# A change to a kernel

A Trainium2 kernel in raw Bass. Each change is traced through the code before it is run; then its result is given, and at the end why.

## The inputs

From the reference program:

~~~python
D_MODEL = 1024
BATCH = 1
SEQ = 256
DEPTH = 2
N_MIXERS = 3
CHUNK = 128
Q_BLOCK = 128
NORM_EPS = 1e-6
MEM_TOKENS = 256
MEM_HEADS = 4
MEM_HEAD_DIM = 128
MEM_WIDTH = MEM_HEADS * MEM_HEAD_DIM
GM_GROUPS = 8
GM_GROUP_DIM = 128
GM_WIDTH = GM_GROUPS * GM_GROUP_DIM
MLA_HEADS = 8
MLA_NOPE = 128
MLA_ROPE = 64
MLA_V = 128
MLA_Q_LORA = 768
MLA_KV_LORA = 256
ROPE_THETA = 10000.0
ML_HEADS = 4
ML_DV = 256
ML_DK = 128
CONV_K = 4
FF_DENSE = 2816
N_EXPERTS = 8
TOP_K = 2
FF_EXPERT = 1792
kernel_name = 'hybrid_gmlp_mla_mlstm_memory_moe_trunk'
~~~

The reference program's inputs, by name, type and shape:

~~~text
x: float32 [1, 256, 1024]
mem: float32 [1, 256, 1024]
positions: int32 [1, 256]
attn_norm: float32 [2, 1024]
mem_norm: float32 [2, 1024]
w_mem_kv: float32 [2, 1024, 1024]
ffn_norm: float32 [2, 1024]
final_norm: float32 [1024]
gm_w_in: float32 [1, 1024, 2560]
gm_v_norm: float32 [1, 1024]
gm_w_s: float32 [1, 8, 128, 128]
gm_b_s: float32 [1, 8, 128]
gm_w_out: float32 [1, 1536, 1024]
mla_w_in: float32 [1, 1024, 1600]
mla_q_norm: float32 [1, 768]
mla_w_uq: float32 [1, 768, 1536]
mla_kv_norm: float32 [1, 256]
mla_w_ukv: float32 [1, 256, 2048]
mla_w_out: float32 [1, 1536, 1024]
ml_w_in: float32 [0, 1024, 3592]
ml_conv_w: float32 [0, 4, 1024]
ml_conv_b: float32 [0, 1024]
ml_gate_b: float32 [0, 8]
ml_h_norm: float32 [0, 1024]
ml_w_out: float32 [0, 1536, 1024]
ff_w_gate: float32 [1, 1024, 2816]
ff_w_up: float32 [1, 1024, 2816]
ff_w_down: float32 [1, 2816, 1024]
moe_w_router: float32 [1, 1024, 8]
moe_b_router: float32 [1, 8]
moe_w_gate: float32 [1, 8, 1024, 1792]
moe_w_up: float32 [1, 8, 1024, 1792]
moe_w_down: float32 [1, 8, 1792, 1024]
~~~

## The kernel

This version passes the check below. Parts that the changes do not touch are left out, as marked.

~~~python
import numpy as np
import concourse.bass as bass
from concourse import mybir
from contextlib import ExitStack
F32 = mybir.dt.float32
F32R = mybir.dt.float32r
I32 = mybir.dt.int32
ALU = mybir.AluOpType
ACT = mybir.ActivationFunctionType
AX = mybir.AxisListType
P = 128
D = 1024
SEQ = 256
NT = SEQ // P
# ... lines 15 to 18 left out
NG = GM // P
# ... lines 20 to 27 left out
E = 8
FE = 1792
EB = FE // P
ECH = FE // 2
EN = ECH // 2
EPS = 1e-6
# ... lines 34 to 38 left out
CAT = KD + MH
# ... lines 40 to 49 left out
    for _ in range(3):
# ... lines 51 to 55 left out
def build(nc, x, mem, positions, attn_norm, mem_norm, w_mem_kv, ffn_norm, final_norm,
# ... lines 57 to 60 left out
    def rows(w, k0, k, c0, n):
        return w[k0 * P:(k0 + k) * P, c0:c0 + n].rearrange("(k p) n -> p k n", p=P)
    units = []
    def add(w, k0, k, c0, n):
# ... lines 65 to 92 left out
    for h0, n_heads, c0, c1 in ((0, HEADS, NOPE, QK), (0, 4, 0, NOPE), (4, 4, 0, NOPE)):
# ... lines 94 to 98 left out
    U_MOE = len(units)
# ... lines 100 to 121 left out
    A_OF = numbered(("q0", 2), ("gv0", 1), ("k0", 2), ("v0", 1), ("gv1", 1), ("gu", 2), ("mix", 2),
# ... lines 123 to 131 left out
    A_FF = [A_OF["ff0"], A_OF["ff1"]]
# ... lines 133 to 135 left out
    A_RT = A_OF["router"]
# ... lines 137 to 139 left out
                    ("att1 last", 1), ("lat", 12), ("fn1", 4), ("experts", 0))
    T_X = [T_OF["x0"], T_OF["x1"]]
    T_MEM = [T_OF["mem0"], T_OF["mem1"]]
    T_WS, T_U = T_OF["ws"], T_OF["u"]
    T_FN = [T_OF["fn0"], T_OF["fn1"]]
    T_FH = [T_OF["fh0"], T_OF["fh1"]]
    T_C, T_ROPE = T_OF["c"], T_OF["rope"]
# ... lines 147 to 153 stand in the diff
    N_MEM, N_X, N_FN, N_CQ, N_CKV, N_FINAL = (0, 3), (1, 4), (2, 7), 5, 6, 8
    MEM_GROUPS = [(t, (2 * i, 2 * i + 1), SEQ) for t in range(NT) for i in range(2)]
    LAT_GROUPS = [(t, hs, n) for i in (0, 4)
                  for t, hs, n in ((0, tuple(range(i, i + 4)), P),
                                   (1, (i, i + 1), SEQ), (1, (i + 2, i + 3), SEQ))]
    class Heads:
        def __init__(self, groups, s0, t0, last_out, cat0, values):
# ... lines 161 to 167 left out
    with ctx:
        def sb(name, shape, dt=F32):
            return ctx.enter_context(nc.sbuf_tensor(name, shape, dt))
        def sem(name):
            return ctx.enter_context(nc.semaphore(name))
# ... lines 173 to 175 left out
        xT = [sb(f"xT_{s}", [P, CAT * SEQ], F32R) for s in ("hi", "lo")]
        wk = [sb(f"wk_{s}", [P, 3072], F32R) for s in ("hi", "lo")]
        sel = sb("sel", [P, NT * P], F32R)
        selT = sb("selT", [P, NT * P], F32R)
        h = sb("h", [P, NT, D])
        R1 = sb("R1", [P, 2048])
        R2 = sb("R2", [P, 2048])
        R3 = sb("R3", [P, 4096])
        GB1 = sb("GB1", [P, D])
        GB2 = sb("GB2", [P, D])
# ... lines 186 to 189 left out
        ones = sb("ones", [P, P])
# ... lines 191 to 198 left out
        ssum = sb("ssum", [P, 9, 2])
        rstd = sb("rstd", [P, 9, 2])
        vss = sb("vss", [P, NT, NG])
        vrs = sb("vrs", [P, NT, NG])
        mhalf = sb("mhalf", [P, NT * NG])
# ... lines 204 to 212 left out
        top = sb("top", [P, NT, 8])
        which = sb("which", [P, NT, 8], mybir.dt.uint32)
        half_sum = sb("half_sum", [P, NT, 2])
        ahead = sb("ahead", [P, NT, E])
        rt = sb("rt", [P, 12, NT, E])
        r1 = sb("r1", [P, 10, NT])
        rsm = sb("rsm", [P, NT * 32])
        nround = sb("nround", [P, 1], I32)
        slot_of = sb("slot_of", [P, NT, E])
# ... lines 222 to 228 left out
        A = [[ctx.enter_context(nc.psum_tensor(f"A{p}{t}", [P, 512], F32)) for t in range(2)]
             for p in range(2)]
        T = [ctx.enter_context(nc.psum_tensor(f"T{b}", [P, 512], F32)) for b in range(2)]
        S = [ctx.enter_context(nc.psum_tensor(f"S{b}", [P, 512], F32)) for b in range(2)]
# ... lines 233 to 238 left out
        t_done, s_done = sem("t_done"), sem("s_done")
        mixed_done, route_mm, scat_done = sem("mixed_done"), sem("route_mm"), sem("scat_done")
        a_free = [sem(f"a_free{i}") for i in range(2)]
        t_free = [sem(f"t_free{i}") for i in range(2)]
        s_free = [sem(f"s_free{i}") for i in range(2)]
# ... lines 244 to 250 left out
        rstd_done = sem("rstd_done")
        pool_step = sem("pool_step")
        xn_done = sem("xn_done")
        vss_done, vrs_done, vn_done = sem("vss_done"), sem("vrs_done"), sem("vn_done")
        max_done = sem("max_done")
        exp_done = sem("exp_done")
        prob_done = sem("prob_done")
# ... lines 258 to 270 stand in the diff
        xs_hi, xs_done = sem("xs_hi"), sem("xs_done")
        act_step = sem("act_step")
        dve_step = sem("dve_step")
        out_done = sem("out_done")
        block = ctx.enter_context(nc.Block())
        xTv = [a[:, :].rearrange("p (k s) -> p k s", s=SEQ) for a in xT]
        wkv = [a[:, 0:FB * SEQ].rearrange("p (k s) -> p k s", s=SEQ) for a in wk]
        xg = [a[:, 0:KD * P] for a in xT]
        hT = [a[:, KD * P:KD * P + EB * P] for a in xT]
        xs = [a[:, 0:NT * D].rearrange("p (t d) -> p t d", t=NT) for a in wk]
        ys = [a[:, NT * D:NT * D + D] for a in wk]
        xrow, yrow = R1[:, 0:D], R1[:, D:2 * D]
        xn = R1[:, :].rearrange("p (t d) -> p t d", t=NT)
        gu = xn
        lat = xn
# ... lines 286 to 290 left out
        mk = R3[:, 0:1024].rearrange("p (h s) -> p h s", h=MH)
        mv = R3[:, 1024:2048].rearrange("p (t n) -> p t n", t=NT)
        mq = R3[:, 2048:3072].rearrange("p (h s) -> p h s", h=MH)
        wsT = R3[:, 3072:4096].rearrange("p (g s) -> p g s", g=NG)
        kn = R3[:, 0:2048].rearrange("p (h s) -> p h s", h=HEADS)
        lv = R3[:, 2048:4096].rearrange("p (t n) -> p t n", t=NT)
        fhid = R3[:, 0:NT * FHALF].rearrange("p (t n) -> p t n", t=NT)
        esilu = R3[:, 0:ECH]
        ehid = R3[:, ECH:2 * ECH]
        wsr = R3[:, 0:1024].rearrange("p (g s) -> p g s", g=NG)
# ... lines 301 to 306 stand in the diff
        qr = GB1[:, :].rearrange("p (t h r) -> p t h r", t=NT, h=HEADS)
        qrT = GB2[:, :].rearrange("p (i s) -> p i s", i=4)
        tmp = R3[:, 3072:4096].rearrange("p (i t h r) -> p i t h r", i=4, t=NT, h=4)
        junk, junk_v, junk_end = R3[:, 3072:4096], R3[:, 2048:3072], R1[:, D:2 * D]
        mem_heads = [Heads(MEM_GROUPS, S_MEM[i], T_OF[f"att{i}"], last, KD, mv)
                     for i, last in enumerate((T_OF["att0"] + 7, T_OF["att1 last"]))]
        lat_heads = Heads(LAT_GROUPS, S_LAT, T_OF["lat"], T_OF["lat"] + 11, 0, lv)
# ... lines 314 to 320 left out
        def _(sp):
            def load(u, src):
# ... lines 323 to 327 left out
                if u in (U_QR, *U_UQ):
                    dst = dst.rearrange("p (k h c) -> p k h c", k=k, h=src.shape[2])
                    for kk in range(k):
                        done = raw_full if kk == k - 1 else blocks_in
                        sp.dma_start(dst[:, kk], src[:, kk]).then_inc(done[u % RAW], 16)
                else:
                    sp.dma_start(dst.rearrange("p (k n) -> p k n", n=n), src
                                 ).then_inc(raw_full[u % RAW], 16)
            sp.dma_start(GB2[0:1, :], attn_norm[0:1, :]).then_inc(gb2_first, 16)
            for half in range(2):
                cols = slice(half * 512, (half + 1) * 512)
                sp.dma_start(h[:, :, cols], x[0][:, cols].rearrange("(t p) d -> p t d", p=P)
# ... lines 340 to 354 left out
            def expert_loads(e, ve):
                for j in range(MU):
                    u = U_MOE + j
                    at, half = (u % RAW) * UNIT, UNIT // 2
                    for i in range(2):
                        sp.wait_ge(lo_done, n_pieces(u - RAW, ve) + FINE // 2 * (i + 1))
                        dst = raw[:, at + i * half:at + (i + 1) * half]
                        if j < 8:
                            w = (moe_w_gate, moe_w_up)[j // 2 % 2]
                            k0, c0 = 4 * (j % 2) + 2 * i, ECH * (j // 4)
                            src = w[0, bass.ds(e, 1), k0 * P:(k0 + 2) * P, c0:c0 + ECH]
# ... lines 366 to 368 left out
                        else:
                            c, c0 = (j - 8) // 2, (2 * (j % 2) + i) * half
                            src = moe_w_down[0, bass.ds(e, 1), c * ECH:(c + 1) * ECH, :]
                            sp.dma_start(dst, src.rearrange("e (p k) n -> p (e k n)", p=P)[:, c0:c0 + half]
                                         ).then_inc(half_full[u % RAW][i], 16)
                    if j == 5:
                        for b in range(2):
                            sp.wait_ge(s_free[b], ve + S_MOE // 2 + 1)
                        sp.dma_start(slots[bass.ds(ve, 1)].rearrange("b p d -> p (b d)"), yrow
                                     ).then_inc(y_stored, 16)
                    if j == 9:
                        sp.wait_ge(xg_in, 16 * 2 * NT)
                        sp.wait_ge(t_done, ve * PER_T + T_MOE + 2)
# ... lines 382 to 385 left out
            sp.wait_ge(route_done, 1)
# ... lines 387 to 390 left out
            for t in range(NT):
                sp.wait_ge(xn_done, XN_OF["final"] + t + 1)
                sp.dma_start(out[0, t * P:(t + 1) * P, :], xn[:, t]).then_inc(out_done, 16)
            sp.wait_ge(out_done, 16 * NT)
        @block.tensor
        def _(pe):
# ... lines 397 to 400 left out
            def t_job(j):
                if j >= 2:
                    pe.wait_ge(t_free[j % 2], 2 * (j // 2))
                return T[j % 2]
            def s_job(j):
                if j >= 2:
                    pe.wait_ge(s_free[j % 2], j // 2)
                return S[j % 2]
# ... lines 409 to 442 left out
            def heads_T(u, j, acts, late=(), between=None):
                bank = a_job(j)[0]
# ... lines 445 to 450 left out
            def transposes(j, blocks):
                bank = t_job(j)
                for i, b in enumerate(blocks):
                    last = nc.tensor.transpose(bank[:, i * P:(i + 1) * P], b, ident[:, :])
                last.then_inc(t_done, 1)
# ... lines 456 to 463 left out
            def attend(a, g, scores):
                if g + 1 < a.n:
                    t, hs, n = a.groups[g + 1]
                    bank = s_job(a.s0 + g + 1)
# ... lines 468 to 473 left out
                if g >= 1:
                    t, hs, n = a.groups[g - 1]
                    transposed(a.t_prob(g - 1))
                    bank = t_job(a.t_out(g - 1))
# ... lines 478 to 485 left out
                    last.then_inc(t_done, 1)
# ... lines 487 to 574 left out
            for hf in range(2):
                gu_units, down_units = U_FF[hf]
                j0, tj = A_FF[hf], T_FH[hf]
# ... lines 578 to 691 left out
            def logits(t, half):
                transposed(T_FN[1] + 2 * t + half)
                if t == 0 and half == 0:
                    a_job(A_RT)
                    pe.wait_ge(router_set, 1)
                for kk in range(4 * half, 4 * half + 4):
                    last = nc.tensor.matmul(A[A_RT % 2][t][:, 0:E], xnT[:, kk, t * P:(t + 1) * P], wr[:, kk, :],
# ... lines 699 to 704 stand in the diff
                      (1, 0, 2): lambda: (transposed(att.t_out(5)), turn_h(0, 1)),
                      (1, 1, 2): lambda: turn_h(1, 0),
                      (1, 1, 3): lambda: (logits(0, 0), logits(0, 1))}
            for t in range(NT):
                for c in range(2):
                    u = U_OUT[1][2][c]
                    for kk in range(4):
                        if (t, c, kk) in beside:
                            beside[t, c, kk]()
                        if t == 0:
                            split_ready(u, kk)
                        last = three(pair[c][t][:, :], [a[:, 4 + kk, t * P:(t + 1) * P] for a in xTv],
# ... lines 717 to 746 stand in the diff
                    j = tj + b
                    pe.wait_ge(t_free[j % 2], ve * PER_T + 2 * (j // 2))
                    for i in range(4):
# ... lines 750 to 760 stand in the diff
            last.then_inc(sel_turned, 1)
            def scatter(t):
                for c in range(2):
                    s = S_MOE + 2 + 2 * t + c
                    pe.wait_ge(s_free[s % 2], rounds * (PER_S // 2) + s // 2)
                    for n in range(2):
                        last = nc.tensor.matmul(S[s % 2][:, :], selT[:, t * P:(t + 1) * P],
# ... lines 768 to 770 left out
            def hidden_expert(ve, units4, j, before_second):
                pe.wait_ge(a_free[j % 2], ve * 4 + 2 * (j // 2))
                for n, u in enumerate(units4):
                    if n:
                        before_second()
                    for kk in range(4):
# ... lines 777 to 779 left out
                        for b in range(2):
                            mov = (part(hi, u, kk, b * EN, EN), part(lo, u, kk, b * EN, EN))
                            last = three(A[j % 2][b][:, 0:EN], stat, mov, k == 0, k == 7)
                    last.then_inc(used, 1)
            def hidden_T_expert(ve, c, tj):
                j = A_MOE + 2 * c + 1
                pe.wait_ge(a_free[j % 2], ve * 4 + 2 * (j // 2 + 1))
                for n, nb_ in enumerate((4, 3)):
                    j = tj + n
# ... lines 789 to 793 left out
                    last.then_inc(t_done, 1)
            def down(ve, i):
                u, c, second = U_MOE + 8 + i, i // 2, i % 2
                if i == 0:
                    for s in (S_MOE + 2, S_MOE + 3):
                        pe.wait_ge(s_free[s % 2], ve * (PER_S // 2) + s // 2)
# ... lines 800 to 810 left out
            pe.wait_ge(route_done, 1)
            rounds = pe.value_load(nround[0:1, 0:1], min_val=E, max_val=2 * E)
            t1 = T_MOE + 2
            with pe.Fori(0, rounds) as ve:
                U = U_MOE
                def gathered(b):
                    pe.wait_ge(t_free[(T_MOE + b) % 2], ve * PER_T + 2 * ((T_MOE + b) // 2 + 1))
# ... lines 818 to 840 left out
        def _(act):
            def act_copy(out, in_):
                return nc.scalar.activation(out, in_, ACT.Copy)
            def split(u, it=0, ids=None):
                n = len(bounds(u)) - 1
                if u < U_MOE:
                    act.wait_ge(raw_full[u % RAW], 16 * (u // RAW + 1))
                if u in (U_QR, *U_UQ):
                    act.wait_ge(blocks_in[u % RAW], 16 * (QL // P - 1))
                if u >= SPLIT:
                    act.wait_ge(used, it * MU + u - SPLIT + 1)
                for i in range(n) if ids is None else ids:
                    if u >= U_MOE and i % (n // 2) == 0:
                        act.wait_ge(half_full[u % RAW][i // (n // 2)],
                                    it * (16 * MU // RAW) + 16 * ((u - U_MOE) // RAW + 1))
                    act_copy(piece(hi, SPLIT, u, i), piece(raw, RAW, u, i)).then_inc(hi_done, 1)
            def square_sums(n, src, n_cols=D, c0=0, scratch=junk):
                for t in range(NT):
                    if n or t:
                        act.wait_ge(ssum_done, 2 * n + t)
                    nc.scalar.activation(scratch[:, 0:n_cols], src[:, t, c0:c0 + n_cols], ACT.Square,
                                         accum_out=ssum[:, n, t:t + 1]).then_inc(ssum_done, 1)
            def t_bank(j, n=4):
                act.wait_ge(t_done, j + 1)
                return T[j % 2][:, 0:n * P].rearrange("p (k s) -> p k s", k=n)
            def t_hi(j, out, n=4):
                act_copy(out, t_bank(j, n)).then_inc(t_free[j % 2], 1)
# ... lines 868 to 874 left out
            def attend(a, g, scale_of):
                if g + 1 < a.n:
# ... lines 877 to 879 left out
                    if g >= 1:
                        act.wait_ge(t_done, a.t_prob(g - 1) + 1)
                    for i in range(len(hs)):
                        last = nc.scalar.activation(PP[:, (g + 1) % 2, i * n:(i + 1) * n],
                                                    S[gg % 2][:, i * n:(i + 1) * n], ACT.Exp,
                                                    bias=nb[:, gg, i:i + 1], scale=scale_of(t),
                                                    accum_out=den[:, gg, i:i + 1])
                    last.then_inc(s_free[gg % 2], 1)
                if 0 <= g < a.n:
                    j = a.t_prob(g)
                    if g >= 2:
                        act.wait_ge(t_done, a.t_out(g - 2) + 1)
                    act_copy(PPT[:, g % 2, :].rearrange("p (k s) -> p k s", k=4), t_bank(j)
                             ).then_inc(t_free[j % 2], 2)
                if g >= 1:
                    t, hs, _ = a.groups[g - 1]
# ... lines 896 to 916 left out
            def gelu(u, j, dst, i):
                act.wait_ge(used, u + 1)
                for t in range(NT):
                    nc.scalar.activation(dst[:, t, i * 512:(i + 1) * 512], A[j % 2][t][:, :], ACT.Gelu,
                                         scale=scaled(N_X[0], t)).then_inc(a_free[j % 2], 1)
# ... lines 922 to 924 left out
            act.wait_ge(rstd_done, N_X[0] + 1)
# ... lines 926 to 935 left out
            act_copy(mv[:, 0, :], A[j % 2][0][:, :]).then_inc(a_free[j % 2], 1)
# ... lines 937 to 968 left out
            act.wait_ge(rstd_done, N_FN[0] + 1)
            for hf in range(2):
                gu_units, down_units = U_FF[hf]
                j0, tj = A_FF[hf], T_FH[hf]
# ... lines 973 to 975 left out
                for c in range(4):
# ... lines 977 to 982 left out
                    for t in range(NT):
                        nc.scalar.activation(fsilu[:, t, :], A[j % 2][t][:, 0:FCH], ACT.Silu,
                                             scale=scaled(N_FN[0], t)).then_inc(a_free[j % 2], 1)
# ... lines 986 to 1011 left out
            act_copy(mv[:, 0, :], A[j % 2][0][:, :]).then_inc(a_free[j % 2], 1)
            half_hi(T_X[1], wkv, 1)
            split(U_V1[1] + 2)
            act.wait_ge(rstd_done, N_X[1] + 1)
            for i, (c0, n) in enumerate(C_CHUNKS):
                j = A_C + i
                act.wait_ge(used, U_C[i] + 1)
                if c0 + n > D:
                    nc.scalar.activation(kraw[:, 0, :], A[j % 2][0][:, D - c0:n], ACT.Copy,
                                         scale=scaled(N_X[1], 0))
                    n = D - c0
                nc.scalar.activation(lat[:, 0, c0:c0 + n], A[j % 2][0][:, 0:n], ACT.Copy,
                                     scale=scaled(N_X[1], 0)).then_inc(a_free[j % 2], 1)
# ... lines 1025 to 1049 left out
            def keys_values(i):
                u, j = U_UKV[i], A_UKV + 2 * i
                act.wait_ge(used, u + 1)
                act_copy(kn[:, 4 * i:4 * i + 2, :], A[j % 2][0][:, :].rearrange("p (h s) -> p h s", h=2)
                         ).then_inc(a_free[j % 2], 1)
                j += 1
                act_copy(lv[:, 0, i * 512:(i + 1) * 512], A[j % 2][0][:, :]).then_inc(a_free[j % 2], 1)
            act.wait_ge(s_done, S_MEM[1] + 4)
            keys_values(0)
            for t in range(NT):
                act_copy(qrT[:, :, t * P:(t + 1) * P], t_bank(T_ROPE + t)
                         ).then_inc(t_free[(T_ROPE + t) % 2], 2)
            j = T_ROPE + 2
            act.wait_ge(t_done, j + 1)
            act_copy(krT[:, :, :].rearrange("p b s -> p (b s)"), T[j % 2][:, :]).then_inc(t_free[j % 2], 2)
# ... lines 1065 to 1076 left out
            def router_in(t, half):
                j = T_FN[1] + 2 * t + half
                act_copy(xnT[:, 4 * half:4 * half + 4, t * P:(t + 1) * P], t_bank(j)
                         ).then_inc(t_free[j % 2], 2)
            def half_square(t, half):
                j, n = A_OUT[1] + half, N_FN[1]
                act.wait_ge(a_free[j % 2], 2 * (j // 2) + t + 1)
                if half or t:
                    act.wait_ge(half_summed, t + half)
                if t:
# ... lines 1087 to 1093 stand in the diff
                    act.wait_ge(rstd_done, N_FN[1] + 1)
                else:
                    act.wait_ge(rstd_0, 1)
                nc.scalar.activation(xs[0][:, t, :], xn[:, t, :], ACT.Copy, scale=scaled(N_FN[1], t)
                                     ).then_inc(xs_hi, 1)
            router_in(0, 0)
# ... lines 1100 to 1115 stand in the diff
                    act.wait_ge(t_done, it * PER_T + j + 1)
                    act_copy(xg[0][:, b * 512:(b + 1) * 512], T[j % 2][:, :]).then_inc(t_free[j % 2], 1)
            def output_rows(c, ve):
                act.wait_ge(used, ve * MU + U_MOE)
                if c == 0:
                    act.wait_ge(y_stored, ve * 16 + 16)
                act_copy(yrow[:, c * 512:(c + 1) * 512], S[(S_MOE + c) % 2][:, :]
                         ).then_inc(s_free[(S_MOE + c) % 2], 1)
            def output_hi(c):
                act.wait_ge(used, rounds * MU + U_MOE)
                act_copy(ys[0][:, c * 512:(c + 1) * 512], S[(S_MOE + c) % 2][:, :]).then_inc(y_hi, 1)
            def silu(c, ve):
                act.wait_ge(used, ve * MU + U_MOE + 4 * c + 2)
                j = A_MOE + 2 * c - 1
                act.wait_ge(a_free[j % 2], ve * 4 + 2 * (j // 2 + 1))
                j = A_MOE + 2 * c
                for b in range(2):
                    nc.scalar.activation(esilu[:, b * EN:(b + 1) * EN], A[j % 2][b][:, 0:EN], ACT.Silu
                                         ).then_inc(a_free[j % 2], 1)
            def hidden_hi(c, tj, ve):
                for n, blocks in enumerate((4, 3)):
                    j, at = tj + n, (7 * c + 4 * n) * P
# ... lines 1138 to 1145 stand in the diff
                                     ).then_inc(rows_ready, 1)
            act.wait_ge(rows_ready, NT)
            act.wait_ge(sel_turned, 1)
            act_copy(selT[:, :], S[S_MOE % 2][:, 0:NT * P]).then_inc(selT_set, 1)
            act.wait_ge(route_done, 1)
            rounds = act.value_load(nround[0:1, 0:1], min_val=E, max_val=2 * E)
            U, t1 = U_MOE, T_MOE + 2
# ... lines 1153 to 1175 left out
            for t in range(NT):
                for c in range(2):
                    s = S_MOE + 2 + 2 * t + c
                    act.wait_ge(s_free[s % 2], rounds * (PER_S // 2) + s // 2 + 1)
                if t:
                    act.wait_ge(ssum_done, 2 * N_FINAL + 1)
                nc.scalar.activation(junk_end, h[:, t, :], ACT.Square,
                                     accum_out=ssum[:, N_FINAL, t:t + 1]).then_inc(ssum_done, 1)
        @block.vector
        def _(dve):
            steps = [0]
            def step(ins):
                steps[0] += 1
                ins.then_inc(dve_step, 1)
                dve.wait_ge(dve_step, steps[0])
            def split(u, it=0, ids=None):
                for i in range(len(bounds(u)) - 1) if ids is None else ids:
                    dve.wait_ge(hi_done, n_pieces(u, it) + i + 1)
                    nc.vector.tensor_tensor(piece(lo, SPLIT, u, i), piece(raw, RAW, u, i),
                                            piece(hi, SPLIT, u, i).bitcast(F32), ALU.subtract
                                            ).then_inc(lo_done, 1)
            def normalise(n, src, dst, gain):
                dve.wait_ge(rstd_done, n + 1)
                for t in range(NT):
                    nc.vector.scalar_tensor_tensor(dst[:, t, :], src[:, t, :], rstd[:, n, t:t + 1],
                                                   gain[:, :], ALU.mult, ALU.mult).then_inc(xn_done, 1)
            def times_gain(half, gain):
                cols = slice(half * 512, (half + 1) * 512)
                times_row(half, gain[:, cols])
            def times_row(half, row):
                cols = slice(half * 512, (half + 1) * 512)
# ... lines 1207 to 1209 left out
            def memory_scale(layer):
                dve.wait_ge(rstd_done, N_X[layer] + 1)
                step(nc.vector.tensor_scalar(qscale[:, layer, :], rstd[:, N_X[layer], :], MEM_SCALE, None,
                                             ALU.mult))
            def t_lo(j, out, hi_part, n=4):
                dve.wait_ge(t_free[j % 2], 2 * (j // 2) + 1)
                nc.vector.tensor_tensor(out, T[j % 2][:, 0:n * P].rearrange("p (k s) -> p k s", k=n),
                                        hi_part.bitcast(F32), ALU.subtract).then_inc(t_free[j % 2], 1)
# ... lines 1218 to 1221 left out
            def maxima(a, g, scale_of, causal):
                if g + 1 < a.n:
                    t, hs, n = a.groups[g + 1]
                    gg = a.s0 + g + 1
                    bank = S[gg % 2][:, :].rearrange("p (h s) -> p h s", h=len(hs))
# ... lines 1227 to 1232 left out
                    nc.vector.tensor_scalar(nb[:, gg, 0:len(hs)], mx[:, gg, 0:len(hs)], scale_of(t), None,
                                            ALU.mult).then_inc(max_done, 1)
                if g >= 1:
                    t, hs, _ = a.groups[g - 1]
# ... lines 1237 to 1239 left out
            def probabilities(a, g):
                if g + 1 < a.n:
                    t, hs, n = a.groups[g + 1]
                    gg = a.s0 + g + 1
                    dve.wait_ge(s_free[gg % 2], gg // 2 + 1)
                    step(nc.vector.reciprocal(rden[:, gg, 0:len(hs)], den[:, gg, 0:len(hs)]))
                    p = PP[:, (g + 1) % 2, :].rearrange("p (h s) -> p h s", h=len(hs))
                    nc.vector.tensor_tensor(p, p, rden[:, gg, 0:len(hs)].unsqueeze(2).to_broadcast(
                        [P, len(hs), n]), ALU.mult).then_inc(prob_done, 1)
# ... lines 1249 to 1256 left out
            def memory_values(layer, us):
                j = A_V[layer]
                dve.wait_ge(used, us[1] + 1)
                nc.vector.tensor_copy(mv[:, 1, :], A[j % 2][1][:, :]).then_inc(a_free[j % 2], 1)
            def add_residual(j, c0, n, u):
                dve.wait_ge(used, u + 1)
                for t in range(NT):
                    nc.vector.tensor_tensor(h[:, t, c0:c0 + n], A[j % 2][t][:, 0:n], h[:, t, c0:c0 + n],
                                            ALU.add).then_inc(a_free[j % 2], 1)
# ... lines 1266 to 1285 left out
            for i in range(2):
                j = T_WS + i
                dve.wait_ge(t_done, j + 1)
# ... lines 1289 to 1360 left out
            dve.wait_ge(rstd_done, N_FN[0] + 1)
            def rotary_angles():
# ... lines 1363 to 1369 left out
                for i, quarter in enumerate((np.pi / 2, 0.0)):
# ... lines 1371 to 1375 left out
                    src = ang
                    for c in two_pi_parts():
                        step(nc.vector.scalar_tensor_tensor(csv, turns, -c, src, ALU.mult, ALU.add))
                        src = csv
# ... lines 1380 to 1384 left out
            for hf in range(2):
                gu_units, down_units = U_FF[hf]
                j0, tj = A_FF[hf], T_FH[hf]
# ... lines 1388 to 1433 left out
            for i, (c0, n) in enumerate(C_CHUNKS):
# ... lines 1435 to 1440 left out
                nc.vector.tensor_scalar(lat[:, 1, c0:c0 + n], A[j % 2][1][:, 0:n], rstd[:, N_X[1], 1:2], None,
                                        ALU.mult).then_inc(a_free[j % 2], 1)
                split(U_C[i] + 2)
            dve.wait_ge(rstd_done, N_CKV + 1)
# ... lines 1445 to 1493 left out
            def keys_values(i):
                u, j = U_UKV[i], A_UKV + 2 * i
                dve.wait_ge(used, u + 1)
                nc.vector.tensor_copy(kn[:, 4 * i + 2:4 * i + 4, :],
                                      A[j % 2][1][:, :].rearrange("p (h s) -> p h s", h=2)
                                      ).then_inc(a_free[j % 2], 1)
                j += 1
                nc.vector.tensor_copy(lv[:, 1, i * 512:(i + 1) * 512], A[j % 2][1][:, :]
# ... lines 1502 to 1515 left out
            def add_tile(t, c):
                j = A_OUT[1] + c
                if t:
                    dve.wait_ge(used, U_OUT[1][2][c] + 1)
                else:
                    dve.wait_ge(tile_out, c + 1)
                cols = slice(c * 512, (c + 1) * 512)
                nc.vector.tensor_tensor(h[:, t, cols], A[j % 2][t][:, :], h[:, t, cols], ALU.add
                                        ).then_inc(a_free[j % 2], 1)
            def gain_tile(t, c):
                j = A_OUT[1] + c
# ... lines 1527 to 1536 stand in the diff
                j = A_RT
                if t:
                    dve.wait_ge(rstd_done, N_FN[1] + 1)
                else:
                    dve.wait_ge(rstd_0, 1)
                dve.wait_ge(route_mm, t + 1)
                nc.vector.scalar_tensor_tensor(lg[:, t, :], A[j % 2][t][:, 0:E], rstd[:, N_FN[1], t:t + 1],
                                               br[:, :], ALU.mult, ALU.add).then_inc(a_free[j % 2], 1)
                dve.wait_ge(a_free[j % 2], 2 * (j // 2) + t + 1)
                step(nc.vector.max(top[:, t, :], lg[:, t, :]))
                step(nc.vector.max_index(which[:, t, :], top[:, t, :], lg[:, t, :]))
                step(nc.vector.tensor_tensor(rt[:, 3:5, t, :], lane[:, :].unsqueeze(1).to_broadcast([P, 2, E]),
                                             which[:, t, 0:2].unsqueeze(2).to_broadcast([P, 2, E]), ALU.is_equal))
                nc.vector.tensor_tensor(mask[:, t, :], oh1[:, t, :], oh2[:, t, :], ALU.add).then_inc(mask_done, 1)
            add_tile(0, 0)
            add_tile(0, 1)
            dve.wait_ge(gb1_in, 80)
            gain_tile(0, 0)
# ... lines 1555 to 1581 stand in the diff
                    dve.wait_ge(t_free[j % 2], it * PER_T + 2 * (j // 2) + 1)
                    nc.vector.tensor_tensor(xg[1][:, cols], T[j % 2][:, :], xg[0][:, cols].bitcast(F32),
                                            ALU.subtract).then_inc(t_free[j % 2], 1)
            def output_lo(c):
                dve.wait_ge(y_hi, c + 1)
                cols = slice(c * 512, (c + 1) * 512)
                nc.vector.tensor_tensor(ys[1][:, cols], S[(S_MOE + c) % 2][:, :], ys[0][:, cols].bitcast(F32),
                                        ALU.subtract).then_inc(s_free[(S_MOE + c) % 2], 1)
            def add_rows(k, t):
                step(nc.vector.scalar_tensor_tensor(h[:, t, :], y_from[k][t], gate_row[:, k, t:t + 1],
                                                    h[:, t, :], ALU.mult, ALU.add))
            def add_outputs(t):
                for c in range(2):
                    s = S_MOE + 2 + 2 * t + c
                    dve.wait_ge(scat_done, 2 * t + c + 1)
                    cols = slice(c * 512, (c + 1) * 512)
                    nc.vector.scalar_tensor_tensor(h[:, t, cols], S[s % 2][:, :], gate_last[:, t:t + 1],
                                                   h[:, t, cols], ALU.mult, ALU.add).then_inc(s_free[s % 2], 1)
            def multiply(c, ve, t_before):
                jg, ju = A_MOE + 2 * c, A_MOE + 2 * c + 1
                dve.wait_ge(used, ve * MU + U_MOE + 4 * c + 4)
                dve.wait_ge(a_free[jg % 2], ve * 4 + 2 * (jg // 2 + 1))
                dve.wait_ge(t_done, ve * PER_T + t_before)
                for b in range(2):
                    cols = slice(b * EN, (b + 1) * EN)
                    nc.vector.tensor_tensor(ehid[:, cols], A[ju % 2][b][:, 0:EN], esilu[:, cols],
                                            ALU.mult).then_inc(a_free[ju % 2], 1)
            def hidden_lo(c, tj, ve):
                for n, blocks in enumerate((4, 3)):
                    j, at = tj + n, (7 * c + 4 * n) * P
                    dve.wait_ge(t_free[j % 2], ve * PER_T + 2 * (j // 2) + 1)
# ... lines 1613 to 1621 stand in the diff
            dve.wait_ge(rt_exp, 1)
            step(nc.vector.tensor_scalar(r1[:, 4, :], r1[:, 3, :], 1.0, None, ALU.add))
            step(nc.vector.reciprocal(r1[:, 5, :], r1[:, 4, :]))
            step(nc.vector.tensor_tensor(r1[:, 6, :], r1[:, 3, :], r1[:, 5, :], ALU.mult))
            dve.wait_ge(row_to_set, 1)
            step(nc.vector.tensor_tensor(gate_row[:, :, :], rowf[:, 1], r1[:, 5:7, :], ALU.mult))
            step(nc.vector.tensor_tensor(r1[:, 0, :], oh1[:, :, E - 1], r1[:, 5, :], ALU.mult))
            step(nc.vector.tensor_tensor(r1[:, 1, :], oh2[:, :, E - 1], r1[:, 6, :], ALU.mult))
            step(nc.vector.tensor_tensor(gate_last[:, :], r1[:, 0, :], r1[:, 1, :], ALU.add))
            dve.wait_ge(route_done, 1)
            rounds = dve.value_load(nround[0:1, 0:1], min_val=E, max_val=2 * E)
            U, t1 = U_MOE, T_MOE + 2
# ... lines 1634 to 1662 left out
            for t in range(NT):
                dve.wait_ge(rstd_done, N_FINAL + t + 1)
                nc.vector.scalar_tensor_tensor(xn[:, t, :], h[:, t, :], rstd[:, N_FINAL, t:t + 1],
                                               GB2[:, :], ALU.mult, ALU.mult).then_inc(xn_done, 1)
        @block.gpsimd
        def _(pool):
            steps = [0]
            def step(ins):
                steps[0] += 1
                ins.then_inc(pool_step, 1)
                pool.wait_ge(pool_step, steps[0])
            def gain(dst, vector, done, n=D):
                pool.dma_start(dst, vector.partition_broadcast(P)).then_inc(done, 16)
            def inverse_rms(out, sums, n_values, done, cols):
                step(nc.gpsimd.tensor_scalar(out, sums, 1.0 / n_values, EPS, ALU.mult, ALU.add))
                nc.gpsimd.tensor_tensor(out, out, mhalf[:, 0:cols], ALU.pow).then_inc(done, 1)
# ... lines 1679 to 1681 left out
            nc.gpsimd.memset(ones[:, :], 1.0).then_inc(ones_set, 1)
# ... lines 1683 to 1697 left out
            nc.gpsimd.memset(sel[:, :].bitcast(F32), 0.0).then_inc(zero_set, 1)
# ... lines 1699 to 1712 left out
            inverse_rms(vrs[:, :, :].rearrange("p t g -> p (t g)"), vss[:, :, :].rearrange("p t g -> p (t g)"),
# ... lines 1714 to 1716 left out
            norm(N_FN[0])
# ... lines 1718 to 1726 left out
            gain(GB1[:, QL:D], mla_kv_norm[0], gb1_in)
            norm(N_CQ, QL)
            norm(N_CKV, KVL)
            pool.wait_ge(t_done, T_ROPE + 2)
            gain(GB1[:, :], ffn_norm[1], gb1_in)
            pool.wait_ge(gcol_in, 16)
            pool.wait_ge(rout_in, 32)
            nc.gpsimd.tensor_tensor(wr[:, :, :], wr[:, :, :], gcol[:, :].unsqueeze(2).to_broadcast([P, KD, E]),
                                    ALU.mult).then_inc(router_set, 1)
            pool.wait_ge(t_done, T_FN[1])
            gain(GB2[:, :], final_norm, gb2_in)
            n = N_FN[1]
# ... lines 1739 to 1753 stand in the diff
            step(nc.gpsimd.tensor_scalar(r1[:, 8, 0:1], r1[:, 7, 1:2], -float(P) / E, None, ALU.mult))
            step(nc.gpsimd.tensor_scalar(slot_last[:, :], slot_of[:, :, E - 1], r1[:, 8, 0:1], None, ALU.add))
            pool.wait_ge(t_done, T_ROPE + 3)
            for t in range(NT):
                last = nc.gpsimd.tensor_scalar(sel_end[:, t * P:(t + 1) * P], iota, slot_last[:, t:t + 1], None,
                                               ALU.is_equal)
            last.then_inc(sel_done, 1)
            rowv, rowk = rt[:, 6], rt[:, 7:9]
            step(nc.gpsimd.tensor_scalar(rowv, slot_of[:, :, :], P - 0.5, float(P * (E - 1)), ALU.is_gt, ALU.mult))
            step(nc.gpsimd.tensor_tensor(rowv, rowv, slot_of[:, :, :], ALU.add))
            step(nc.gpsimd.tensor_scalar(rt[:, 5, 0, :], lane[:, :], float(P), None, ALU.mult))
            step(nc.gpsimd.tensor_tensor(rowv, rowv, rt[:, 5, 0, :].unsqueeze(1).to_broadcast([P, NT, E]), ALU.add))
            step(nc.gpsimd.tensor_tensor(rowk, oh, rowv.unsqueeze(1).to_broadcast([P, 2, NT, E]), ALU.mult))
            for n in (4, 2):
                step(nc.gpsimd.tensor_tensor(rowk[:, :, :, 0:n], rowk[:, :, :, 0:n], rowk[:, :, :, n:2 * n], ALU.add))
            step(nc.gpsimd.tensor_tensor(rowf[:, 0], rowk[:, :, :, 0], rowk[:, :, :, 1], ALU.add))
            step(nc.gpsimd.tensor_scalar(row_to[:, :, :], rowf[:, 0], float(P), None, ALU.add))
            step(nc.gpsimd.tensor_scalar(r1[:, 8, 1:2], r1[:, 7, 1:2], float(P), float(P * (E - 1)), ALU.mult, ALU.add))
            step(nc.gpsimd.tensor_scalar(row_kept[:, :, :], rowf[:, 0], r1[:, 8, 1:2], None, ALU.is_lt))
            nc.gpsimd.tensor_scalar(rowf[:, 1], rowf[:, 0], r1[:, 8, 1:2], None, ALU.is_lt).then_inc(row_to_set, 1)
# ... lines 1774 to 1781 left out
            pool.wait_ge(route_done, 1)
            rounds = pool.value_load(nround[0:1, 0:1], min_val=E, max_val=2 * E)
            pool.wait_ge(xg_in, 16 * 2 * NT)
            pool.wait_ge(y_stored, rounds * 16 + 16)
            step(nc.gpsimd.tensor_tensor(row_from[:, :, :], row_to[:, :, :], row_kept[:, :, :], ALU.mult))
# ... lines 1787 to 1812 left out
~~~

## The check

Each version is built for the chip and then run in the instruction-level simulator with its race detector on. The run must end, and the outputs must be finite and agree with the reference within bounds. A version can fail by a data race, a semaphore race, a deadlock, NaN or inf, wrong values, a read of memory that it has not written, or a refusal by the build. The simulator fills memory that was never written with NaN and refuses most reads of bytes that still belong to an earlier tile.

## Change 1, to the kernel above

~~~diff
--- before.py
+++ after.py
@@ -147,7 +147,8 @@
     T_MOE = T_OF["experts"]
     S_MEM = [0, 4]
     S_LAT = 8
-    S_MOE = 14
+    S_GATHER = 14
+    S_MOE = 16
     slots = nc.dram_tensor("slots", (BLOCKS, P, D), F32, kind="Internal").ap()
     slot_rows = slots.rearrange("b p d -> (b p) d")
     XN_OF = numbered(("x0", 4), ("mem0", 2), ("fn0", 4), ("mem1", 2), ("x1", 4), ("fn1", 4), ("final", NT))
@@ -258,13 +259,14 @@
         rope_ang, rope_cs, rope_done = sem("rope_ang"), sem("rope_cs"), sem("rope_done")
         kr_copied = sem("kr_copied")
         c_ready = sem("c_ready")
-        rt_exp_in, rt_exp = sem("rt_exp_in"), sem("rt_exp")
+        rt_exp = sem("rt_exp")
         mask_done, route_done = sem("mask_done"), sem("route_done")
         sel_done, sel_turned, selT_set = sem("sel_done"), sem("sel_turned"), sem("selT_set")
         zero_set, zero_in, row_to_set = sem("zero_set"), sem("zero_in"), sem("row_to_set")
         tile_out, half_summed, rstd_0, gcol_in = (sem("tile_out"), sem("half_summed"), sem("rstd_0"),
                                                   sem("gcol_in"))
         router_set, ahead_set = sem("router_set"), sem("ahead_set")
+        row_mm = sem("row_mm")
         rows_ready, xg_in, xrow_in = sem("rows_ready"), sem("xg_in"), sem("xrow_in")
         y_stored, y_back = sem("y_stored"), sem("y_back")
         y_hi = sem("y_hi")
@@ -301,6 +303,7 @@
         PP = R1[:, 0:1024].rearrange("p (a b) -> p a b", a=2)
         PPT = R1[:, 1024:2048].rearrange("p (a b) -> p a b", a=2)
         iota = R3[:, 3072:3072 + P]
+        xfirst = R3[:, 2 * ECH:2 * ECH + D]
         sel_end = kr[:, 0].rearrange("p t s -> p (t s)")
         rows_n = R2[:, :].rearrange("p (t d) -> p t d", t=NT)
         y_from = [[R2[:, 0:D], R2[:, D:2 * D]], [R3[:, 2 * ECH:2 * ECH + D], GB1[:, :]]]
@@ -699,6 +702,9 @@
                                             start=kk == 0, stop=kk == KD - 1)
                 if half:
                     last.then_inc(route_mm, 1)
+            def spin(n, bank):
+                for _ in range(n):
+                    nc.tensor.matmul(bank[:, :], xT[0][:, 0:P], xT[0][:, 0:512], start=True, stop=True)
             rows_4()
             pair = [A[(A_OUT[1] + c) % 2] for c in range(2)]
             beside = {(1, 0, 0): lambda: (transposed(att.t_out(4)), turn_h(0, 0)),
@@ -717,30 +723,40 @@
                                      (part(hi, u, kk, 0, 512), part(lo, u, kk, 0, 512)), False, kk == 3)
                     last.then_inc(used if t else tile_out, 1)
             logits(1, 0)
+            spin(1, S[1])
             turn_h(1, 1)
+            spin(3, S[1])
+            logits(1, 1)
             pair, total = a_job(A_RT + 1), A[A_RT % 2][0][:, E:2 * E]
             mask = rt[:, 0]
             pe.wait_ge(mask_done, 1)
             nc.tensor.matmul(pair[0][:, 0:E], tris[:, :], mask[:, 0, :], start=True, stop=True)
             nc.tensor.matmul(pair[1][:, 0:E], ones[:, :], mask[:, 0, :], start=True, stop=False)
-            nc.tensor.matmul(total, ones[:, :], mask[:, 0, :], start=True, stop=False)
-            logits(1, 1)
+            spin(5, S[1])
             pe.wait_ge(mask_done, 2)
             nc.tensor.matmul(pair[1][:, 0:E], tris[:, :], mask[:, 1, :], start=False, stop=True
                              ).then_inc(route_mm, 1)
-            nc.tensor.matmul(total, ones[:, :], mask[:, 1, :], start=False, stop=True
-                             ).then_inc(route_mm, 1)
-            def gather(tj):
-                for b in range(2):
-                    bank = t_job(tj + b)
-                    for i in range(4):
-                        d = 4 * b + i
-                        for n, (src, t) in enumerate(((xs[0], 0), (xs[1], 0), (xs[0], 1), (xs[1], 1))):
-                            if b == 0 and i == 0 and n == 3:
-                                pe.wait_ge(xs_done, NT)
-                            last = nc.tensor.matmul(bank[:, i * P:(i + 1) * P], src[:, t, d * P:(d + 1) * P],
-                                                    sel[:, t * P:(t + 1) * P], start=n == 0, stop=n == 3)
-                    last.then_inc(t_done, 1)
+            for t in range(NT):
+                last = nc.tensor.matmul(total, ones[:, :], mask[:, t, :], start=t == 0, stop=t == NT - 1)
+            last.then_inc(route_mm, 1)
+            spin(3, S[1])
+            for b in range(2):
+                bank, cols = s_job(S_GATHER + b), slice(b * 512, (b + 1) * 512)
+                for n, (src, t) in enumerate(((xs[0], 0), (xs[0], 1), (xs[1], 0), (xs[1], 1))):
+                    if b == 0 and n < 2:
+                        pe.wait_ge(xs_hi, t + 1)
+                        pe.wait_ge(sel_done, t + 1)
+                    if n == 2 and b == 0:
+                        pe.wait_ge(xs_done, 1)
+                    if n == 3:
+                        pe.wait_ge(xs_done, 2 + b)
+                    last = nc.tensor.matmul(bank[:, :], sel[:, t * P:(t + 1) * P], src[:, t, cols],
+                                            start=n == 0, stop=n == 3)
+                last.then_inc(row_mm, 1)
+            for b in range(2):
+                pe.wait_ge(s_free[(S_GATHER + b) % 2], S_GATHER // 2 + 1)
+                transposes(T_MOE + b, [xfirst[:, (4 * b + i) * P:(4 * b + i + 1) * P] for i in range(4)])
+            spin(2, A[A_RT % 2][1])
             def turn_rows(tj, ve):
                 pe.wait_ge(xrow_in, ve * 16 + 16)
                 for b in range(2):
@@ -750,11 +766,7 @@
                         last = nc.tensor.transpose(T[j % 2][:, i * P:(i + 1) * P],
                                                    xrow[:, (4 * b + i) * P:(4 * b + i + 1) * P], ident[:, :])
                     last.then_inc(t_done, 1)
-            pe.wait_ge(xs_done, 1)
-            pe.wait_ge(xs_hi, NT)
-            pe.wait_ge(sel_done, 1)
-            gather(T_MOE)
-            pe.wait_ge(sel_done, 2)
+            pe.wait_ge(sel_done, NT + 1)
             bank = s_job(S_MOE)
             for t in range(NT):
                 last = nc.tensor.transpose(bank[:, t * P:(t + 1) * P], sel_end[:, t * P:(t + 1) * P], ident[:, :])
@@ -1087,7 +1099,8 @@
                     act.wait_ge(ssum_done, 2 * n + t)
                 done = ssum_done if half else half_summed
                 nc.scalar.activation(junk[:, half * 512:(half + 1) * 512], h[:, t, half * 512:(half + 1) * 512],
-                                     ACT.Square, accum_out=half_sum[:, t, half:half + 1]).then_inc(done, 1)
+                                     ACT.Square, scale=D ** -0.5, accum_out=half_sum[:, t, half:half + 1]
+                                     ).then_inc(done, 1)
             def rows_hi(t):
                 act.wait_ge(xn_done, XN_OF["fn1"] + 2 * t + 2)
                 if t:
@@ -1100,16 +1113,18 @@
             half_square(0, 0)
             router_in(0, 1)
             half_square(0, 1)
+            split(U_MOE, 0, (0,))
             rows_hi(0)
             half_square(1, 0)
             router_in(1, 0)
-            split(U_MOE, 0, (0,))
+            split(U_MOE, 0, (1, 2))
             half_square(1, 1)
             router_in(1, 1)
             rows_hi(1)
-            split(U_MOE, 0, (1, 2, 3))
-            act.wait_ge(rt_exp_in, 1)
-            nc.scalar.activation(r1[:, 3, :], r1[:, 2, :], ACT.Exp).then_inc(rt_exp, 1)
+            split(U_MOE, 0, (3,))
+            def first_rows():
+                act.wait_ge(row_mm, 1)
+                act_copy(xfirst[:, 0:512], S[S_GATHER % 2][:, :]).then_inc(s_free[S_GATHER % 2], 1)
             def gathered_hi(tj, it):
                 for b in range(2):
                     j = tj + b
@@ -1138,8 +1153,11 @@
                     act.wait_ge(t_done, ve * PER_T + j + 1)
                     act_copy(hT[0][:, at:at + blocks * P], T[j % 2][:, 0:blocks * P]
                              ).then_inc(t_free[j % 2], 1)
+            first_rows()
             gathered_hi(T_MOE, 0)
             split(U_MOE + 1)
+            act.wait_ge(ahead_set, 1)
+            nc.scalar.activation(r1[:, 3, :], r1[:, 2, :], ACT.Exp).then_inc(rt_exp, 1)
             act.wait_ge(route_mm, NT)
             for t in range(NT):
                 nc.scalar.activation(rows_n[:, t, :], xn[:, t, :], ACT.Copy, scale=scaled(N_FN[1], t)
@@ -1527,10 +1545,10 @@
                 dve.wait_ge(a_free[j % 2], 2 * (j // 2) + t + 1)
                 cols = slice(c * 512, (c + 1) * 512)
                 nc.vector.tensor_tensor(xn[:, t, cols], h[:, t, cols], GB1[:, cols], ALU.mult).then_inc(xn_done, 1)
-            def rows_lo(t):
+            def rows_lo(t, c0, n):
                 dve.wait_ge(xs_hi, t + 1)
-                nc.vector.scalar_tensor_tensor(xs[1][:, t, :], xn[:, t, :], rstd[:, N_FN[1], t:t + 1],
-                                               xs[0][:, t, :].bitcast(F32), ALU.mult, ALU.subtract
+                nc.vector.scalar_tensor_tensor(xs[1][:, t, c0:c0 + n], xn[:, t, c0:c0 + n], rstd[:, N_FN[1], t:t + 1],
+                                               xs[0][:, t, c0:c0 + n].bitcast(F32), ALU.mult, ALU.subtract
                                                ).then_inc(xs_done, 1)
             mask, lg, oh1, oh2 = (rt[:, i] for i in (0, 1, 3, 4))
             def choose(t):
@@ -1555,27 +1573,34 @@
             gain_tile(0, 1)
             add_tile(1, 0)
             gain_tile(1, 0)
-            rows_lo(0)
-            add_tile(1, 1)
+            split(U_MOE, 0, (0,))
+            rows_lo(0, 0, D)
             dve.wait_ge(rout_in, 32)
             choose(0)
+            add_tile(1, 1)
             gain_tile(1, 1)
+            split(U_MOE, 0, (1,))
             choose(1)
+            rows_lo(1, 0, 512)
             dve.wait_ge(mask_done, NT)
             dve.wait_ge(consts, 2)
             j = A_RT + 1
             dve.wait_ge(route_mm, NT + 1)
             for t in range(NT):
-                last = nc.vector.tensor_scalar(sel[:, t * P:(t + 1) * P], iota, A[j % 2][t][:, 0:1],
-                                               mask[:, t, 0:1], ALU.is_equal, ALU.mult)
-            last.then_inc(sel_done, 1)
+                nc.vector.tensor_scalar(sel[:, t * P:(t + 1) * P], iota, A[j % 2][t][:, 0:1],
+                                        mask[:, t, 0:1], ALU.is_equal, ALU.mult).then_inc(sel_done, 1)
+            rows_lo(1, 512, 512)
             dve.wait_ge(route_mm, NT + 2)
+            step(nc.vector.tensor_reduce(r1[:, 7, 0:1], A[A_RT % 2][0][:, E:2 * E], AX.X, ALU.max))
+            step(nc.vector.tensor_scalar(r1[:, 7, 1:2], r1[:, 7, 0:1], P + 0.5, float(E), ALU.is_gt, ALU.mult))
+            nc.vector.tensor_scalar(nround[:, :], r1[:, 7, 1:2], float(E), None, ALU.add).then_inc(route_done, 1)
             for t in range(NT):
                 nc.vector.tensor_copy(ahead[:, t, :], A[j % 2][t][:, 0:E]).then_inc(a_free[j % 2], 1)
-            nc.vector.tensor_reduce(r1[:, 7, 0:1], A[A_RT % 2][0][:, E:2 * E], AX.X, ALU.max).then_inc(ahead_set, 1)
-            dve.wait_ge(ahead_set, 1)
-            nc.vector.tensor_tensor(r1[:, 2, :], top[:, :, 1], top[:, :, 0], ALU.subtract).then_inc(rt_exp_in, 1)
-            rows_lo(1)
+            dve.wait_ge(a_free[j % 2], 2 * (j // 2 + 1))
+            nc.vector.tensor_tensor(r1[:, 2, :], top[:, :, 1], top[:, :, 0], ALU.subtract).then_inc(ahead_set, 1)
+            dve.wait_ge(row_mm, 2)
+            nc.vector.tensor_copy(xfirst[:, 512:D], S[(S_GATHER + 1) % 2][:, :]
+                                  ).then_inc(s_free[(S_GATHER + 1) % 2], 1)
             def gathered_lo(tj, it, banks=(0, 1)):
                 for b in banks:
                     j, cols = tj + b, slice(b * 512, (b + 1) * 512)
@@ -1613,9 +1638,8 @@
                     nc.vector.tensor_tensor(hT[1][:, at:at + blocks * P], T[j % 2][:, 0:blocks * P],
                                             hT[0][:, at:at + blocks * P].bitcast(F32), ALU.subtract
                                             ).then_inc(t_free[j % 2], 1)
-            split(U_MOE, 0, (0,))
             gathered_lo(T_MOE, 0, (0,))
-            split(U_MOE, 0, (1, 2))
+            split(U_MOE, 0, (2,))
             gathered_lo(T_MOE, 0, (1,))
             split(U_MOE, 0, (3,))
             split(U_MOE + 1)
@@ -1739,15 +1763,15 @@
             for t in range(NT):
                 pool.wait_ge(half_summed, t + 1)
                 pool.wait_ge(ssum_done, 2 * n + t + 1)
-                step(nc.gpsimd.tensor_tensor(ssum[:, n, t:t + 1], half_sum[:, t, 0:1], half_sum[:, t, 1:2], ALU.add))
-                inverse_rms(rstd[:, n, t:t + 1], ssum[:, n, t:t + 1], D, rstd_done if t else rstd_0, 1)
+                step(nc.gpsimd.tensor_scalar(rstd[:, n, t:t + 1], half_sum[:, t, 0:1], half_sum[:, t, 1:2], EPS,
+                                             ALU.add, ALU.add))
+                nc.gpsimd.tensor_tensor(rstd[:, n, t:t + 1], rstd[:, n, t:t + 1], mhalf[:, 0:1], ALU.pow
+                                        ).then_inc(rstd_done if t else rstd_0, 1)
             nc.gpsimd.iota(iota, pattern=[[1, P]], base=0, channel_multiplier=0,
                            allow_small_or_imprecise_dtypes=True).then_inc(consts, 1)
             mask, oh = rt[:, 0], rt[:, 3:5]
             pool.wait_ge(mask_done, NT)
             pool.wait_ge(ahead_set, 1)
-            step(nc.gpsimd.tensor_scalar(r1[:, 7, 1:2], r1[:, 7, 0:1], P + 0.5, float(E), ALU.is_gt, ALU.mult))
-            nc.gpsimd.tensor_scalar(nround[:, :], r1[:, 7, 1:2], float(E), None, ALU.add).then_inc(route_done, 1)
             step(nc.gpsimd.tensor_scalar(slot_of[:, :, :], ahead[:, :, :], 1e4, None, ALU.add))
             step(nc.gpsimd.tensor_tensor(slot_of[:, :, :], slot_of[:, :, :], mask, ALU.mult))
             step(nc.gpsimd.tensor_scalar(slot_of[:, :, :], slot_of[:, :, :], -1e4, None, ALU.add))
~~~

### Trace

1. The diff, hunk by hunk.
   - `S_GATHER = 14` is new and `S_MOE` moves to 16.
   - `rt_exp_in` goes and `row_mm` is new.
   - `xfirst` is a new view, R3 columns 1792 to 2816 (`ECH` is 896).
   - `spin(n, bank)` is new: PE matmuls reading `xT[0][:, 0:512]`.
   - PE routing: `logits(1, 1)` moves before the mask sums, spins go into `S[1]` and `A[A_RT % 2][1]`, and the gather becomes row products in S jobs 14 and 15 followed by transposes T_MOE and T_MOE+1. The `sel_done` wait becomes 3.
   - ACT: `half_square` gains a scale, pieces of `split(U_MOE)` move, `first_rows` is new, and the Exp moves.
   - DVE: `rows_lo` takes columns, splits move, `sel_done` rises per tile, `nround` is computed here, and a copy goes to `xfirst[:, 512:D]`.
   - Pool: rstd by one `tensor_scalar` and a pow. The `nround` code leaves.

2. S slots: do 14 and 15 shift a wait? `s_job(14)` returns `S[0]` and waits `s_free[0]` for 7, and `s_job(15)` returns `S[1]` and waits `s_free[1]` for 7. Jobs 0 to 13 give seven frees per bank. `first_rows` makes `s_free[0]` 8 and the DVE copy makes `s_free[1]` 8. The transposes wait `S_GATHER // 2 + 1` = 8 for both. `s_job(16)` waits 8 on bank 0, which is met. Bank parities stay, and later waits are written from `S_MOE`, so two more jobs are matched by one more free per bank.

3. Spins into `S[1]`: could they overwrite scores still being read? Job 13 is the last earlier user of `S[1]`. DVE `probabilities` waits `s_free` for that group before it raises `prob_done`, and the attention output that follows precedes the spins in PE order. The next reader of `S[1]` waits `row_mm` 2, after the job 15 product, whose first matmul has `start=n == 0`. These spins do no harm.

4. Gather counts. DVE raises `xs_done` for `rows_lo(0, 0, D)` (1), `rows_lo(1, 0, 512)` (2) and `rows_lo(1, 512, 512)` (3). PE needs tile 0 low at n=2 and waits 1. At n=3 it waits `2 + b`, that is 2 for columns 0 to 512 and 3 for 512 to 1024. `sel_done` reaches 2 from the DVE loop and 3 from Pool's `last.then_inc(sel_done, 1)`, and PE waits `NT + 1` = 3 for `sel_end`. Pool's increment could count as one of the first two only if it came early, but Pool waits `ahead_set`, which DVE raises after both sel writes. The counts close.

5. Can the moved splits deadlock? ACT `split(U_MOE, 0, (0,))` now stands before `rows_hi(0)`. It needs `used`, which the t=1 output products raise. The ones it waits for, at c=0, stand behind `turn_h(0, 0)` and `turn_h(0, 1)`, hence DVE `add_tile(0, 0)` and `add_tile(0, 1)`, which come before DVE's `split(U_MOE, 0, (0,))`. `logits(0, ·)` needs `router_in(0, 0)` and `(0, 1)`, both ahead of that ACT split. The piece order stays 0, 1, 2, 3 on both engines. `choose(0)` needs `route_mm` 1 and `rstd_0`, and Pool's `rstd_0` needs `half_square(0, 1)`, issued earlier. No cycle shows in the printed lines; `SPLIT` itself is among those left out.

6. Values and operands. Square with scale D**-0.5 accumulates x²/D, so adding the two halves and EPS gives the mean plus EPS; Pool then raises that to `mhalf`. Pool reads SBUF only. `nround` now comes from DVE reading `A[A_RT % 2][0]` after `route_mm` 4. Pool reads `r1[:, 7, 1:2]` after `ahead_set`, and DVE's `step` waited for that write. The Exp waits `ahead_set`, raised by the instruction that writes `r1[:, 2, :]`.

7. `xfirst`: columns 1792 to 2816 lie over `kn` and `lv`, which the attention reads on PE before the gather; `row_mm` follows those in PE order. Columns 0 to 512 are written by ACT and 512 to 1024 by DVE, and each transpose group waits the matching `s_free`. `iota` starts at 3072, past its end. Clean.

8. The last spin: `spin(2, A[A_RT % 2][1])`, straight after `transposes(T_MOE + b, ...)` for b=1. The output bank first: `choose(1)` read it before `mask_done` 2, which PE waited on, and DVE's `total` is in the other bank, so the output side closes.

9. Its operands: does anyone rewrite `xT[0][:, 0:512]` while it runs? The matmul reads `xT[0][:, 0:P]` and `xT[0][:, 0:512]`. The view `xg = [a[:, 0:KD * P] for a in xT]` makes `xg[0]` columns 0 to 1024 of the same tensor. ACT runs `gathered_hi(T_MOE, 0)` with `act_copy(xg[0][:, b * 512:(b + 1) * 512], T[j % 2][:, :])`; b=0 writes exactly columns 0 to 512.

10. What orders the two? ACT's copy for b=0 waits `t_done` for `T_MOE + 1`, raised by the first transposes. PE then waits `s_free[1]` 8 from DVE, issues the second transposes, and issues the spin with no further wait. The ACT copy therefore may start before the spin, during it or after it. The spin raises no semaphore, and PE waits for nothing that ACT raises after that copy before the spin. The Trainium skill's overview says engines run in parallel and synchronize only through semaphores, and calls unsynced concurrent access to the same memory a real hazard.

11. Are the earlier spins exposed too? They precede both T_MOE transposes on PE; the skill's TensorE page says matmuls start and complete in program order, so `t_done` at T_MOE+1 covers them. Only the final spin reads after the release. Its result is discarded, so values would not reveal it, but the read and write of SBUF remain unordered.

12. Weighing: slots, counts, values and `xfirst` hold on the printed lines. The unordered pair is PE's final spin reading `xT[0][:, 0:512]` against ACT's first `gathered_hi` copy writing it, present on every run since no semaphore joins them. The forecast is a data race reported by the detector.

Verdict before the run: it fails with a data race (chance of passing: 8 in 100).

### Result

The version failed with a data race.

~~~text
RaceCondition: Single-core race (core 0)
READ(xT_hi) without proper synchronization with prior op WRITE(xT_hi) which is Activation instruction #313, but this READ is only synchronized with Activation instructions through #312.
Prior Instruction I-5020 : ACT Activation wait:S[t_done]>=78 out=[dt.float32r@xT_hi_set:[[3072, 128], [1, 512]]] in=[dt.float32@T1_set:[[512, 128], [1, 512]], 0, 1, 0] func=ActivationFunctionType.Copy  update:S[t_free1]++1
Current Instruction I-3851 :  PE Matmult out=[dt.float32@A01_set:[[512, 128], [1, 512]]] in=[dt.float32r@xT_hi_set:[[3072, 128], [1, 512]], dt.float32r@xT_hi_set:[[3072, 128], [1, 128]]] start_tensor_calc=True stop_tensor_calc=True tile_size=(128, 128) tile_position=(0, 0) 
~~~

## Trying a fix

Steps 9 to 11 found this fault. The WRITE, Activation instruction #313 (I-5020), waits t_done 78 and copies T1 into xT_hi columns 0 to 512; the READ is Matmult I-3851 into A01, the final spin, synchronized only through #312. A repair can give that read columns which nobody rewrites before a later PE signal.

~~~diff
--- before.py
+++ after.py
@@ -705,5 +705,5 @@
             def spin(n, bank):
                 for _ in range(n):
-                    nc.tensor.matmul(bank[:, :], xT[0][:, 0:P], xT[0][:, 0:512], start=True, stop=True)
+                    nc.tensor.matmul(bank[:, :], hT[0][:, 0:P], hT[0][:, 0:512], start=True, stop=True)
             rows_4()
             pair = [A[(A_OUT[1] + c) % 2] for c in range(2)]
~~~

hT[0] begins at column KD * P, so the spins now read columns 1024 to 1536, outside both xg copies. The output products read those blocks earlier on PE, so they are written. hidden_hi rewrites them only after t_done from transposes that PE issues after the spin. No wait or count changes. The risk is a left-out write to these columns, or a second fault behind this race; both look small. Chance of passing: 85 in 100.

The patched version passed the check.

The pass confirms, in the simulator, that spins reading `hT[0]` race with no write the detector saw; the patched version was not run on a chip. The patch cures the fault, since the last spin no longer reads columns that the `xg` copies write, and it adds no wait. That `hidden_hi` comes behind the spin rests partly on left-out lines, which hold the job numbers and the calls in the expert loop; the pass bears it out for the simulator. All 14 spins stay in place. The first 12 also change operand, which they did not need.

## Why change 1 failed

The deciding rule, from the Trainium skill's overview, is that engines run in parallel and are ordered only by semaphores. PE's program order puts the final spin after the transposes that release ACT's copy. In between, PE waits on `s_free[1]` from DVE and, in `t_job(T_MOE + 1)`, on the frees of earlier jobs in the other T bank; neither wait follows that copy.

Before the change no matmul stood there reading `xT[0]`: after the `t_done` of the gather's first bank, PE went on with matmuls that read `xs` and `sel`, and then with the transposes of `sel_end`.

On a chip the spin's product is discarded: no printed line reads it, and `hidden_expert` starts afresh with `k == 0`. Likely only the checker objects; not run.

The trace in hindsight. Steps 9 and 10 decided it, and the message shows that pair. Step 10 leaves out the `t_free` wait in `t_job`, which does not order the pair.

Recounted: seven frees per S bank before job 14, eight after job 15; `xs_done` 1, 2, 3; `sel_done` 3; `route_mm` 4; `xfirst` 1792 to 2816.

Step 5 rested on `SPLIT` and the unit numbering, which are left out. The pass of the patched version bears out, for the simulator, what steps 2 to 8 closed, since only the operands of the spins differ there. For step 11 it says less: the earlier spins no longer read columns 0 to 512, so their safety there still rests on PE's order.

To carry over. When filler matmuls are added to keep PE busy, list every view of the tensor they read and check that no other engine is already released to write those columns, even if the product is discarded.
